# A change to a kernel

A Trainium2 kernel in Tile for eight cores. Each change is traced through the code before it is run; then its result is given, and at the end why.

## The inputs

From the reference program:

~~~python
D_MODEL = 1024
BATCH = 1
SEQ = 256
DEPTH = 2
N_MIXERS = 3
D_FF = 2816
RMS_EPS = 1e-6
S5_WIDTH = D_MODEL
S5_GROUP = 16
S5_GROUPS = S5_WIDTH // S5_GROUP
S5_STATE = 64
S5_CHUNK = 128
S5_DT_MIN = 1e-3
S5_DT_MAX = 1e-1
SB_HEAD_DIM = 64
SB_HEADS = D_MODEL // SB_HEAD_DIM
SB_BLOCK = 128
LRU_WIDTH = D_MODEL
LRU_BLOCK_WIDTH = 256
LRU_BLOCKS = LRU_WIDTH // LRU_BLOCK_WIDTH
LRU_CONV = 4
LRU_C = 8.0
N_S5 = len(range(0, DEPTH, N_MIXERS))
N_SB = len(range(1, DEPTH, N_MIXERS))
N_LRU = len(range(2, DEPTH, N_MIXERS))
kernel_name = "hybrid_s5_stickbreak_rglru_macaron"
~~~

The reference program's inputs, by name, type and shape, before any split over the cores:

~~~text
x: bfloat16 [1, 256, 1024]
ffn1_norm: bfloat16 [2, 1024]
ffn1_w_in: bfloat16 [2, 1024, 5632]
ffn1_w_out: bfloat16 [2, 2816, 1024]
mix_norm: bfloat16 [2, 1024]
ffn2_norm: bfloat16 [2, 1024]
ffn2_w_in: bfloat16 [2, 1024, 5632]
ffn2_w_out: bfloat16 [2, 2816, 1024]
final_norm: bfloat16 [1024]
s5_w_in: bfloat16 [1, 1024, 1024]
s5_lam_re: bfloat16 [1, 64, 64]
s5_lam_im: bfloat16 [1, 64, 64]
s5_log_dt: bfloat16 [1, 64]
s5_b_re: bfloat16 [1, 64, 64, 16]
s5_b_im: bfloat16 [1, 64, 64, 16]
s5_c_re: bfloat16 [1, 64, 16, 64]
s5_c_im: bfloat16 [1, 64, 16, 64]
s5_d: bfloat16 [1, 1024]
s5_w_out: bfloat16 [1, 1024, 2048]
sb_w_qkv: bfloat16 [1, 1024, 3072]
sb_w_out: bfloat16 [1, 1024, 1024]
lru_w_in: bfloat16 [0, 1024, 2048]
lru_conv_w: bfloat16 [0, 4, 1024]
lru_conv_b: bfloat16 [0, 1024]
lru_w_a: bfloat16 [0, 4, 256, 256]
lru_b_a: bfloat16 [0, 4, 256]
lru_w_x: bfloat16 [0, 4, 256, 256]
lru_b_x: bfloat16 [0, 4, 256]
lru_lambda: bfloat16 [0, 1024]
lru_w_out: bfloat16 [0, 1024, 1024]
~~~

## The kernel

This version passes the check below. Parts that the changes do not touch are left out, as marked.

~~~python
import math
from concourse import mybir
import concourse.bass as bass
AF = mybir.ActivationFunctionType
ALU = mybir.AluOpType
AX = mybir.AxisListType
BF = mybir.dt.bfloat16
F32 = mybir.dt.float32
ALL = ("core_a", "core_b", "hbm")
D = 1024
EPS = 1e-6
HT = 128
NEG = -1.0e30
MAGIC = 12582912.0
E_ = mybir.EngineType
ENG = {E_.PE, E_.SP, E_.DVE, E_.Activation, E_.Pool}
def input_shard_spec():
    return {
        "x": (None, None, ALL),
        "ffn1_norm": (None, ALL),
        "ffn2_norm": (None, ALL),
        "mix_norm": (None, ALL),
        "final_norm": (ALL,),
        "ffn1_w_out": (None, ALL, None),
        "ffn2_w_out": (None, ALL, None),
        "s5_w_in": (None, None, ALL),
        "s5_lam_re": (None, ALL, None),
        "s5_lam_im": (None, ALL, None),
        "s5_log_dt": (None, ALL),
        "s5_b_re": (None, ALL, None, None),
        "s5_b_im": (None, ALL, None, None),
        "s5_c_re": (None, ALL, None, None),
        "s5_c_im": (None, ALL, None, None),
        "s5_d": (None, ALL),
        "sb_w_out": (None, None, ALL),
    }
def kernel(tc, ins, outs):
    nc = tc.nc
    out = outs[0]
    DEP = mybir.DependencyInfo(mybir.DependencyClass.Sync, mybir.DependencyReason.DATA)
    def after(later, earlier):
        if earlier is not None:
            tc.add_manual_dep(later.ins, earlier.ins.name, DEP, reason="pace loads")
    with tc.sbuf_pool(name="cst", bufs=1) as cp, tc.sbuf_pool(name="wrk", bufs=2) as wp, tc.psum_pool(
        name="ps", bufs=1
    ) as pp, tc.manual_schedule(engines=ENG):
        def sb(shape, dt, name):
            return cp.tile(shape, dt, name=name)
        def tmp(shape, dt, name, bufs=2):
            return wp.tile(shape, dt, name=name, tag=name, bufs=bufs)
        def big(shape, name):
            n = math.prod(shape[1:])
            t = wp.tile([128, 264], F32, name=name, tag="big", bufs=11)[:, :n]
            if len(shape) == 3:
                return t.rearrange("p (a b) -> p a b", a=shape[1])
            if len(shape) == 4:
                return t.rearrange("p (a b c) -> p a b c", a=shape[1], b=shape[2])
            return t
        def ps_mm(shape=(128, 2, 128), dt=F32):
            return pp.tile(list(shape), dt, name="mm", tag="mm", bufs=3)
        def ps_pt(shape=(128, 4, 128), dt=F32):
            return pp.tile(list(shape), dt, name="pt", tag="pt", bufs=2)
        def ps_sm(shape=(128, 128), dt=F32):
            return pp.tile(list(shape), dt, name="sm", tag="sm", bufs=2)
        def ps_st(shape=(128, 128), dt=F32):
            return pp.tile(list(shape), dt, name="st", tag="st", bufs=1)
        names = ["x"]
        for nm in ("f0", "s5", "f1", "f2", "sb", "f3"):
            names += [nm + "_p", nm + "_h"]
        hnames = ["x"] + [nm + "_h" for nm in ("f0", "s5", "f1", "f2", "sb", "f3")]
        rx = {}
        for n in names:
            for s in range(2):
                rx[n, s] = sb([128, 8, HT], BF, f"rx_{n}_{s}")
        rs = {}
        rse = {}
        for n in hnames:
            for s in range(2):
                rse[n, s] = sb([128, 9, 1], F32, f"rs_{n}_{s}")
                rs[n, s] = rse[n, s][:, 0:8]
                if n == "x":
                    nc.vector.memset(rse[n, s][:, 8], EPS)
        nsem = len(rx) + len(rs)
        xin = sb([128, 2, 128], BF, "xin")
        gb1 = sb([128, 2], BF, "gb1")
        gb = sb([128, 8], BF, "gb")
        G_F1, G_MX, G_F2, G_FIN = 0, 2, 4, 6
        nc.scalar.dma_start(out=xin[:], in_=ins["x"][0].rearrange("(s t) f -> t s f", s=2))
        pid = nc.sync.partition_id()
        with nc.allow_non_contiguous_dma(reason="small"):
            nc.scalar.dma_start(out=gb1[:], in_=ins["ffn1_norm"].rearrange("l p -> p l"))
        ones = sb([128, 128], F32, "ones")
        nc.vector.memset(ones[:], 1.0)
        dz = sb([128, 512], BF, "dz")
        nc.vector.memset(dz[:], 0.0)
        identf = sb([128, 128], F32, "identf")
        nc.gpsimd.affine_select(
            out=identf[:], in_=ones[:], compare_op=ALU.is_equal, fill=0.0, base=0, pattern=[[-1, 128]], channel_multiplier=1
        )
        identb = sb([128, 128], BF, "identb")
        nc.vector.tensor_copy(identb[:], identf[:])
        onesb = sb([128, 1], BF, "onesb")
        nc.vector.memset(onesb[:], 1.0 / D)
        nhalf = sb([128, 1], F32, "nhalf")
        nc.vector.memset(nhalf[:], -0.5)
        gf = sb([128, 8], F32, "gf")
        gh = sb([128, 8], F32, "gh")
        gx = sb([128, 1], F32, "gx")
        dum = sb([128, 1], F32, "dum")
        def table(func):
            nc.scalar.activation(out=dum[:], in_=nhalf[:], func=func)
        def warm(ps, n, w=512):
            for _ in range(n):
                nc.tensor.matmul(ps[:, 0:w], lhsT=dz[:, 0:128], rhs=dz[:, 0:w], start=True, stop=True)
        win, wout = [], []
        for i in range(3):
            win.append(sb([128, 2, 8, 352], BF, f"win{i}"))
            wout.append(sb([128, 3, D], BF, f"wout{i}"))
        win.append(win[0])
        wout.append(wout[0])
        s5win = sb([128, 8, 128], BF, "s5win")
        s5wout = sb([128, 2, 8, 128], BF, "s5wout")
        wqkv = sb([128, 3, 8, 128], BF, "wqkv")
        sbwo = sb([128, 8, 128], BF, "sbwo")
        wsrc = [
            (ins["ffn1_w_in"], ins["ffn1_w_out"], 0),
            (ins["ffn2_w_in"], ins["ffn2_w_out"], 0),
            (ins["ffn1_w_in"], ins["ffn1_w_out"], 1),
            (ins["ffn2_w_in"], ins["ffn2_w_out"], 1),
        ]
        def ld_win(i, g, h):
            w, _, l = wsrc[i]
            return nc.sync.dma_start(
                out=win[i][:, g, 4 * h : 4 * h + 4, :],
                in_=w[l, 512 * h : 512 * h + 512, bass.ds(pid * 352 + 2816 * g, 352)].rearrange("(k p) f -> p k f", p=128),
            )
        def ld_wout(i, part):
            _, w, l = wsrc[i]
            if part == 0:
                return nc.sync.dma_start(
                    out=wout[i][:, 0:2, :], in_=w[l, 0:256, :].rearrange("(k p) f -> p k f", p=128)
                )
            return nc.sync.dma_start(out=wout[i][0:96, 2, :], in_=w[l, 256:352, :])
        def ld_cols(dst, src):
            return nc.sync.dma_start(out=dst, in_=src.rearrange("(k p) f -> p k f", p=128))
        def loads_ffn(i):
            return [(lambda g=g, h=h: ld_win(i, g, h)) for g in range(2) for h in range(2)] + [
                (lambda p=p: ld_wout(i, p)) for p in range(2)
            ]
# ... lines 150 to 156 left out
        BL = sb([128, 2, 4, 4, 2, 16], BF, "p_BL")
        WX = sb([128, 2, 4, 4, 128], BF, "p_WX")
        def small_a():
            with nc.allow_non_contiguous_dma(reason="small"):
                for g in range(2):
                    nc.scalar.dma_start(
                        out=ldt[64 * g : 64 * g + 64, :],
                        in_=ins["s5_log_dt"][0].rearrange("(k g) -> g k", g=2)[g][None, :].broadcast_to([64, 4]),
                    )
                nc.scalar.dma_start(out=lre[:], in_=ins["s5_lam_re"][0].rearrange("(k g) s -> (g s) k", g=2))
                nc.scalar.dma_start(out=lim[:], in_=ins["s5_lam_im"][0].rearrange("(k g) s -> (g s) k", g=2))
        def small_b():
            with nc.allow_non_contiguous_dma(reason="small"):
                for t, n in ((cre, "s5_c_re"), (cim, "s5_c_im")):
                    nc.gpsimd.dma_start(
                        out=t[:], in_=ins[n][0].rearrange("g h s -> (g h) s").unsqueeze(1).broadcast_to([128, 2, 64])
                    )
        def small_c():
            with nc.allow_non_contiguous_dma(reason="small"):
                nc.sync.dma_start(out=bre[:], in_=ins["s5_b_re"][0].rearrange("(k g) s h -> (g s) k h", g=2))
                nc.sync.dma_start(out=bim[:], in_=ins["s5_b_im"][0].rearrange("(k g) s h -> (g s) k h", g=2))
        def small_d():
            with nc.allow_non_contiguous_dma(reason="small"):
                nc.sync.dma_start(out=gb[:, 2:4], in_=ins["mix_norm"].rearrange("l p -> p l"))
                nc.sync.dma_start(out=gb[:, 4:6], in_=ins["ffn2_norm"].rearrange("l p -> p l"))
                nc.sync.dma_start(out=gb[:, 6:7], in_=ins["final_norm"].rearrange("(p o) -> p o", o=1))
                nc.sync.dma_start(
                    out=growb[:], in_=ins["final_norm"].rearrange("(o p) -> o p", o=1).broadcast_to([128, 128])
                )
                nc.sync.dma_start(out=gb[:, 7:8], in_=ins["s5_d"][0].rearrange("(p o) -> p o", o=1))
# ... lines 187 to 192 left out
        def pool_consts():
            for lo, n, st_ in ((0, 5, 1), (5, 8, 4), (13, 9, 32)):
                nc.gpsimd.iota(
                    it[:, lo : lo + n],
                    pattern=[[st_, n]],
                    base=0,
                    channel_multiplier=0,
                    allow_small_or_imprecise_dtypes=True,
                )
        def pool_consts1():
            nc.gpsimd.memset(WX[:, 1].rearrange("p b c d -> p (b c d)"), 0.0)
        def pool_consts2():
            nc.gpsimd.affine_select(
                out=mk[:], in_=ones[:, 0:8], compare_op=ALU.is_ge, fill=0.0, base=0, pattern=[[-16, 8]], channel_multiplier=1
            )
            nc.gpsimd.affine_select(
                out=mk[:], in_=mk[:], compare_op=ALU.is_ge, fill=0.0, base=15, pattern=[[16, 8]], channel_multiplier=-1
            )
            nc.gpsimd.memset(dec[:], 0.0)
        def gains():
            nc.vector.tensor_copy(gf[:, 0:2], gb1[:])
            nc.vector.tensor_copy(gf[:, 2:8], gb[:, 2:8])
            nc.vector.tensor_scalar(gh[:], gf[:], 0.5, None, ALU.mult)
        queue = []
        def ld_s5wout(v):
            return ld_cols(s5wout[:, v], ins["s5_w_out"][0, :, bass.ds(pid * 128 + D * v, 128)])
        L1, L2, L3 = loads_ffn(1), loads_ffn(2), loads_ffn(3)
        def ld_qkv(v):
            return ld_cols(wqkv[:, v], ins["sb_w_qkv"][0, :, bass.ds(pid * 128 + D * v, 128)])
        queue += [lambda: ld_s5wout(1), L1[0], lambda: ld_s5wout(0)] + L1[1:] + L2[:4]
        queue += [lambda: ld_qkv(0)] + L2[4:] + [L3[0], lambda: ld_qkv(1), L3[1], lambda: ld_qkv(2), L3[2]]
        queue += [lambda: ld_cols(sbwo[:], ins["sb_w_out"][0])] + L3[3:]
        def pace(gate, n):
            for _ in range(n):
                if queue:
                    after(queue.pop(0)(), gate)
        groups = [list(range(8))]
        with tc.collective(
            replica_groups=groups, shared_outs=[t[:] for t in rx.values()] + [t[:] for t in rs.values()], sems=nsem
        ) as cc:
            sems = list(cc.sems)
            def allgather(dst, src):
                sem = sems.pop(0)
                inc = cc.remote_dma_broadcast_einops(dst, src, remote_sem=sem, repeat="R p f -> S p R f")
                cc.wait_inc(sem, inc, acquire=[dst])
            def alltoall(dst, src):
                sem = sems.pop(0)
                inc = cc.remote_dma_broadcast_einops(dst, src, remote_sem=sem, rearrange="R p S f -> S p R f")
                cc.wait_inc(sem, inc, acquire=[dst])
            hP = [None, None]
            hgP = [None, None]
            rstd = [None, None]
            rb = [None, None]
            sqs = [None, None]
            def fin_a(s, dve=False):
                sq = tmp([128, HT], BF, "sq")
                if dve:
                    i = nc.vector.tensor_tensor(out=sq[:], in0=hP[s][:], in1=hP[s][:], op=ALU.mult)
                else:
                    i = nc.scalar.activation(out=sq[:], in_=hP[s][:], func=AF.Square)
                sqs[s] = sq
                return i
            def fin_b(s, name):
                st = ps_st()
                nc.tensor.matmul(st[:, 0:1], lhsT=sqs[s][:], rhs=onesb[:], start=True, stop=True)
                ms = sb([128, 1], F32, f"ms_{name}_{s}")
                i = nc.vector.tensor_copy(ms[:], st[:, 0:1])
                allgather(rs[name, s], ms[:])
                return i
            def fin_c(s, gnext):
                if gnext is not None:
                    t = tmp([128, HT], F32, "hgP", 4)
                    nc.scalar.activation(out=t[:], in_=hP[s][:], func=AF.Copy, scale=gf[:, gnext : gnext + 1])
                    hgP[s] = t
            rstf = [None, None]
            def stats(s, name, dt=BF, mid=None, both=False):
                a = tmp([128, 1], F32, "st_a", 4)
                nc.vector.tensor_reduce(out=a[:], in_=rse[name, s][:, :, 0], op=ALU.add, axis=AX.X)
                if mid:
                    mid()
                r = tmp([128, 1], dt, "rstd" if dt == F32 else "rstdb", 4)
                nc.gpsimd.tensor_tensor(out=r[:], in0=a[:], in1=nhalf[:], op=ALU.pow)
                rstd[s] = r
                if both:
                    r = tmp([128, 1], F32, "rstd", 4)
                    nc.gpsimd.tensor_tensor(out=r[:], in0=a[:], in1=nhalf[:], op=ALU.pow)
                    rstf[s] = r
            def bcast_mm(s, st=None):
                st = st or ps_st()
                nc.tensor.matmul(
                    st[:],
                    lhsT=rstd[s][:].broadcast_to([128, 128]),
                    rhs=(identf if rstd[s].dtype == F32 else identb)[:],
                    start=True,
                    stop=True,
                )
                return st
            def bcast_r(s, st=None, act=False):
                st = st or bcast_mm(s)
                t = tmp([128, HT], F32, "rb", 4)
                if act:
                    nc.scalar.copy(t[:], st[:])
                else:
                    nc.vector.tensor_copy(t[:], st[:])
                rb[s] = t
            class FFN:
                def __init__(self, i, src, name, gcur, gnext, tiles=None):
                    self.i, self.src, self.name, self.gcur, self.gnext = i, src, name, gcur, gnext
                    self.tiles = tiles or {}
                    self.act = [None, None]
                    self.part = {}
                    self.pairs = {}
                def mm(self, s, c, gs=(0, 1), ks=range(8), bc=None):
                    m = 128 if c < 2 else 96
                    if (s, c) not in self.tiles:
                        self.tiles[s, c] = ps_mm() if c < 2 else (ps_mm((128, 128)), ps_sm())
                    ps = self.tiles[s, c]
                    hall = rx[self.src, s]
                    for g in gs:
                        o_ = ps[g][:m] if type(ps) is tuple else ps[:m, g, :]
                        for k in ks:
                            if bc is not None and k == 5:
                                self.bc = bcast_mm(bc)
                            nc.tensor.matmul(
                                o_,
                                lhsT=win[self.i][:, g, k, 128 * c : 128 * c + m],
                                rhs=hall[:, k, :],
                                start=k == 0,
                                stop=k == 7,
                                skip_group_check=True,
                            )
                def ev_a(self, s, c, mid=None, mid1=None):
                    if self.act[s] is None:
                        self.act[s] = tmp([128, 3, HT], BF, "act", 3)
                    m = 128 if c < 2 else 96
                    tv = tmp([128, 2, HT], BF, "tv", 4)
                    ps = self.tiles[s, c]
                    sl = tmp([128, HT], BF, "sl", 4)
                    def silu():
                        nc.scalar.activation(out=sl[:m], in_=tv[:m, 0, :], func=AF.Silu)
                    if c < 2:
                        nc.vector.tensor_tensor(
                            out=tv[:m], in0=ps[:m], in1=rb[s][:m].unsqueeze(1).broadcast_to([m, 2, HT]), op=ALU.mult
                        )
                        if mid1:
                            mid1()
                        silu()
                    else:
                        for g in range(2):
                            i_ = ps[g][:m] if type(ps) is tuple else ps[:m, g, :]
                            nc.vector.tensor_tensor(out=tv[:m, g], in0=i_, in1=rb[s][:m], op=ALU.mult)
                            if g == 0:
# ... lines 345 to 348 left out
                def ev_b(self, s, c):
                    m = 128 if c < 2 else 96
                    sl, tv = self.part[s, c]
                    nc.vector.tensor_tensor(out=self.act[s][:m, c, :], in0=sl[:m], in1=tv[:m, 1, :], op=ALU.mult)
                def out(self, s, mid=None, act_all=False, hook=None, pts=None, midj=3, mids=None, dve_b=1, split=False, jo=(0, 2, 4, 6, 1, 3, 5, 7)):
                    snd = tmp([128, 8, HT], BF, "psend", 2)
                    p7 = None if pts or act_all or not split else ps_sm()
                    pts = pts or [ps_pt((128, 2, 128)), ps_pt((128, 2, 128)), ps_mm(), ps_mm()]
                    def om(j, ks):
                        for k in ks:
                            kk = 128 if k < 2 else 96
                            nc.tensor.matmul(
                                p7[:] if p7 is not None and j == 7 else pts[j // 2][:, j % 2, :],
                                lhsT=wout[self.i][:kk, k, 128 * j : 128 * j + 128],
                                rhs=self.act[s][:kk, k, :],
                                start=(k == 0 and (j % 2 == 0 or (j == 7 and p7 is not None))),
                                stop=k == 2,
                                skip_group_check=True,
                            )
# ... lines 368 to 375 left out
                    for b in range(4):
# ... lines 377 to 384 left out
                        elif act_all or b != dve_b:
                            last = nc.scalar.copy(o_, pts[b][:])
                        else:
                            last = nc.vector.tensor_copy(o_, pts[b][:])
                            if hook and p7 is None:
# ... lines 390 to 392 left out
                def sum2(self, s, extra):
                    r = rx[self.name + "_p", s]
                    ps = self.sps = ps_sm()
                    for i, e in enumerate(extra):
                        nc.tensor.matmul(ps[:], lhsT=identb[:], rhs=e[:], start=i == 0, stop=False)
                    for k in range(8):
                        nc.tensor.matmul(ps[:], lhsT=identb[:], rhs=r[:, k, :], start=False, stop=k == 7)
                    return ps
                def send2(self, s, ps):
                    send = tmp([128, HT], BF, "send", 4)
                    nc.vector.tensor_scalar(send[:], ps[:], gh[:, self.gcur : self.gcur + 1], None, ALU.mult)
                    return send
                def pair(self, s):
                    r = rx[self.name + "_p", s]
                    p = tmp([128, 4, HT], BF, "pair", 2)
                    nc.vector.tensor_tensor(out=p[:], in0=r[:, 0:4, :], in1=r[:, 4:8, :], op=ALU.add)
                    self.pairs[s] = p
                def sum_t(self, s):
# ... lines 411 to 427 left out
                def sum_h(self, s, dve, mid=None):
                    h = tmp([128, HT], F32, "hP", 4)
                    nc.vector.scalar_tensor_tensor(
                        out=h[:], in0=self.sps[:], scalar=0.5, in1=hP[s][:], op0=ALU.mult, op1=ALU.add
                    )
                    hP[s] = h
                    if mid:
                        mid()
                    return fin_a(s, dve)
                def sum_a(self, s, early=False):
                    r = rx[self.name + "_p", s]
                    ps = self.sps = ps_sm()
# ... lines 440 to 444 left out
                    gcur = self.gcur
                    self.early = early
                    if early:
                        self.sum_h(s, True)
                    send = tmp([128, HT], BF, "send", 4)
                    i = nc.vector.scalar_tensor_tensor(
                        out=send[:], in0=ps[:], scalar=gh[:, gcur : gcur + 1], in1=hgP[s][:], op0=ALU.mult, op1=ALU.add
                    )
                    if early:
                        i = fin_b(s, self.name + "_h")
                    allgather(rx[self.name + "_h", s][:], send[:])
                    return i
                def sum_b(self, s, dve=False):
                    if not self.early:
                        self.sum_h(s, dve)
                    fin_c(s, self.gnext)
                def first(self, prev_a, prev_b, early=True, pre=False, nostats=False, prev_p=None):
                    if not pre:
                        if not nostats:
                            stats(0, self.src)
                        self.mm(0, 0)
                    self.mm(0, 1, (0,), bc=0)
                    bcast_r(0, self.bc)
                    self.mm(0, 1, (1,))
                    self.ev_a(0, 0, mid1=prev_p)
                    self.ev_a(0, 1)
                    if early:
                        self.mm(0, 2, (0,))
                        self.ev_b(0, 0)
                        prev_a(None)
                        self.ev_b(0, 1)
                        self.mm(0, 2, (1,))
                        prev_h, prev_c = prev_b
                        self.ev_a(0, 2, prev_h)
                        self.ev_b(0, 2)
                        prev_c()
                    else:
                        prev_a(lambda: (self.ev_b(0, 0), self.ev_b(0, 1)))
                        self.mm(0, 2)
                        prev_h, prev_c = prev_b
                        self.ev_a(0, 2, prev_h)
                        self.ev_b(0, 2)
                        prev_c()
                def rest(self, prev_fin, n, midj=3, sdt=BF):
                    pace(self.out(0, mid=prev_fin, hook=lambda: stats(1, self.src)), n[0])
                    self.mm(1, 0)
                    self.mm(1, 1, (0,), bc=1)
                    bcast_r(1, self.bc)
                    self.mm(1, 1, (1,))
                    self.ev_a(1, 0, mid1=lambda: self.pair(0))
                    self.ev_a(1, 1)
                    self.mm(1, 2, (0,))
                    self.ev_b(1, 0)
                    self.sum_a(0)
                    self.ev_b(1, 1)
                    self.mm(1, 2, (1,))
                    self.ev_a(1, 2, lambda: pace(self.sum_h(0, False), 1))
                    self.ev_b(1, 2)
                    fin_c(0, self.gnext)
                    nm = self.name + "_h"
                    pace(self.out(1, mid=lambda: fin_b(0, nm), hook=lambda: stats(0, nm, sdt), midj=midj), n[1])
# ... lines 506 to 522 left out
                def sumx_h(self, s):
                    allgather(rx[self.name + "_h", s][:], self.snd[:])
                def sumx_r(self, s):
                    h = tmp([128, HT], F32, "hP", 4)
                    nc.scalar.activation(out=h[:], in_=self.sps[:], func=AF.Copy, scale=0.5)
                    hP[s] = h
                    t = tmp([128, HT], F32, "hgP", 4)
                    nc.scalar.activation(
                        out=t[:], in_=self.sps[:], func=AF.Copy, scale=gh[:, self.gnext : self.gnext + 1]
                    )
                    hgP[s] = t
# ... lines 534 to 571 left out
                def tail_fin(self, n):
                    i = fin_b(1, self.name + "_h")
                    pace(i, n)
                    return i
            S = {}
            def s5_setup_pre():
                V = nc.vector
# ... lines 579 to 582 left out
                V.tensor_tensor(out=t2[:], in0=lim[:], in1=lim[:], op=ALU.mult)
                V.tensor_tensor(out=t1[:], in0=t1[:], in1=t2[:], op=ALU.add)
                V.reciprocal(inv[:], t1[:])
                ivr = sb([128, 4], F32, "p_ivr")
# ... lines 587 to 590 left out
            def s5_setup_0(m0, m1):
                V = nc.vector
# ... lines 593 to 600 left out
                V.tensor_tensor(out=xr[:], in0=lre[:], in1=dt[:], op=ALU.mult)
                V.tensor_scalar(xb[:], xi[:], MAGIC, MAGIC, ALU.add, ALU.subtract)
                xm = sb([128, 5, 4], F32, "p_xm")
                V.tensor_tensor(
# ... lines 605 to 620 left out
                m0()
                V.tensor_scalar(a[:, 1], a[:, 0], 0.25, None, ALU.add)
                m1()
                V.tensor_scalar(b[:], a[:], MAGIC, MAGIC, ALU.add, ALU.subtract)
                V.tensor_tensor(out=a[:], in0=a[:], in1=b[:], op=ALU.subtract)
                tr = sb([128, 2, 22, 4], F32, "p_tr")
# ... lines 627 to 629 left out
            def s5_setup_1(part):
                V = nc.vector
# ... lines 632 to 640 left out
                if part == -1:
                    lr, li = S["lr"], S["li"]
                    t = S["q"] = [sb([128, 4], F32, f"p_q{i}") for i in range(4)]
                    stt(out=t[0][:], in0=lr[:, 1], scalar=-1.0, in1=ivr[:], op0=ALU.add, op1=ALU.mult)
                    stt(out=t[1][:], in0=lr[:, 1], scalar=-1.0, in1=ivi[:], op0=ALU.add, op1=ALU.mult)
                    V.tensor_tensor(out=t[2][:], in0=li[:, 1], in1=ivi[:], op=ALU.mult)
                    V.tensor_tensor(out=t[3][:], in0=li[:, 1], in1=ivr[:], op=ALU.mult)
                    return
                lr, li, t = S["lr"], S["li"], S["q"]
                if part == 1:
                    qr = sb([128, 4], F32, "p_qr")
                    qi = sb([128, 4], F32, "p_qi")
                    V.tensor_tensor(out=qr[:], in0=t[0][:], in1=t[2][:], op=ALU.add)
                    V.tensor_tensor(out=qi[:], in0=t[3][:], in1=t[1][:], op=ALU.subtract)
                    qrb = qr[:].unsqueeze(1).broadcast_to(sh)
# ... lines 656 to 665 left out
                V.tensor_tensor(out=ber[:], in0=c[0][:], in1=c[1][:], op=ALU.subtract)
                V.tensor_tensor(out=bei[:], in0=c[2][:], in1=c[3][:], op=ALU.add)
            def s5_bb(i):
                sh4 = [128, 4, 4, 16]
                if i == 0:
                    S["bw"] = [big(sh4, f"bb{n}") for n in range(4)]
                a = S["ber" if i in (0, 2) else "bei"][:].unsqueeze(3).broadcast_to(sh4)
                b = (bre if i in (0, 3) else bim)[:].unsqueeze(1).broadcast_to(sh4)
                nc.gpsimd.tensor_tensor(out=S["bw"][i], in0=a, in1=b, op=ALU.mult)
            def s5_setup_2(part, gs=(0, 1)):
                V = nc.vector
                w = S["bw"]
                for g in gs:
                    q = slice(64 * g, 64 * g + 64)
                    if part == 1:
                        i = V.tensor_tensor(out=BL[q, 0, :, :, g, :], in0=w[0][q], in1=w[1][q], op=ALU.subtract)
                    else:
                        i = V.tensor_tensor(out=BL[q, 1, :, :, g, :], in0=w[2][q], in1=w[3][q], op=ALU.add)
                return i
            def s5_setup_n():
                nc.scalar.activation(out=S["sinp"][:, 1], in_=S["sinp"][:, 0], func=AF.Copy, scale=-1.0)
            def s5_setup_t(part):
                V = nc.gpsimd
                tr, mag = S["tr"], S["mag"]
                shp = [128, 4, 9, 8]
                def A(i):
                    return tr[:, i, 13:22].rearrange("p a k -> p k a").unsqueeze(3).broadcast_to(shp)
                def B(i):
                    return tr[:, i, 5:13].rearrange("p b k -> p k b").unsqueeze(2).broadcast_to(shp)
                def v(x):
                    return x.rearrange("p k (a b) -> p k a b", b=8)
                if part == 0:
# ... lines 698 to 701 left out
                    V.tensor_tensor(out=t[1][:], in0=A(1), in1=B(0), op=ALU.mult)
                    V.tensor_tensor(out=v(S["sinp"][:, 0]), in0=t[0][:], in1=t[1][:], op=ALU.add)
                    return
                t, cos = S.get("te"), S.get("cos")
# ... lines 706 to 709 left out
                elif part == 4:
                    V.tensor_tensor(out=v(cos[:]), in0=t[0][:], in1=t[1][:], op=ALU.subtract)
                else:
                    for j in range(2):
                        nc.scalar.copy(
# ... lines 715 to 718 left out
            def s5_setup_m():
                par = sb([128, 2], F32, "p_par")
                km = sb([128, 4], F32, "p_km")
                nc.vector.tensor_reduce(out=par[:], in_=mk[:].rearrange("p (k q) -> p q k", q=2), op=ALU.add, axis=AX.X)
                nc.vector.tensor_reduce(out=km[:], in_=mk[:].rearrange("p (k q) -> p k q", q=2), op=ALU.add, axis=AX.X)
                S.update(par=par, km=km)
            wxp = []
            def s5_setup_b(j):
                pt = (ps_mm if j else ps_sm)([128, 4, 128], BF)
                for t in range(4):
                    nc.tensor.transpose(pt[:, t, :], BL[:, j, 3 - t].rearrange("p k g h -> p (k g h)"), identb[:])
                S["pc", j] = sb([128, 4, 128], BF, f"p_pc{j}")
                return nc.scalar.copy(S["pc", j][:], pt[:])
            def s5_wx(j, k, act=False):
                q = slice(32 * k, 32 * k + 32)
                if act:
                    nc.scalar.copy(WX[q, j, :, k, :], S["pc", j][q])
                else:
                    nc.vector.tensor_copy(WX[q, j, :, k, :], S["pc", j][q])
            def s5_setup_dd():
                dd = sb([128, 128], BF, "p_dd")
                nc.vector.tensor_scalar(dd[:], identb[:], gf[:, 7:8], None, ALU.mult)
                S["dd"] = dd
            cms = []
            def s5_setup_cm(js=(0, 1)):
                for j in js:
                    c = (cre, cim)[j]
                    cm = sb([128, 2, 64], BF, f"p_cm{j}")
                    nc.vector.tensor_tensor(
                        out=cm[:], in0=c[:], in1=S["par"][:].unsqueeze(2).broadcast_to([128, 2, 64]), op=ALU.mult
                    )
                    cms.append(cm)
            def s5_setup_c():
                pt = ps_mm([128, 2, 128], BF)
                for j in range(2):
                    nc.tensor.transpose(pt[:, j, :], cms[j][:].rearrange("p a b -> p (a b)"), identb[:])
                ct = sb([128, 2, 4, 32], BF, "p_CT")
                nc.scalar.copy(ct[:].rearrange("p j a b -> p j (a b)"), pt[:])
                CT = [ct[:, j] for j in range(2)]
                nct = sb([128, 4, 32], BF, "p_nct")
                S["CT"], S["nct"] = CT, nct
            def s5_setup_nc():
                nc.scalar.activation(out=S["nct"][:], in_=S["CT"][1], func=AF.Copy, scale=-1.0)
# ... lines 762 to 775 left out
            def s5_k_ev():
                KD = S["KD"] = sb([128, 4, 128], BF, "p_KD")
                for k in range(4):
                    m = slice(32 * k, 32 * k + 32)
                    nc.scalar.activation(
                        out=KD[:, :, m], in_=S["pk"][:, :, m], func=AF.Copy, scale=S["km"][:, k : k + 1]
                    )
            def s5_d_ops(h, part, P_):
                CT = S["CT"]
                if "VV" not in S:
                    S["VV"] = sb([128, 2, 4, 4, 32], BF, "p_VV")
                VV = S["VV"]
# ... lines 788 to 793 left out
                nct = S["nct"][:].unsqueeze(1).broadcast_to(sv)
                a, b = (ct[0], ct[1]) if part == 0 else (nct, ct[0])
                return [
                    lambda: P_.tensor_tensor(out=v[0], in0=lrv, in1=a, op=ALU.mult),
# ... lines 798 to 804 left out
            def s5_u_mm(s, src, mid=None):
                hall = rx[src, s]
                ps = ps_sm() if s else ps_pt((128, 128))
                for k in range(8):
                    if k == 4 and mid:
                        mid()
                    nc.tensor.matmul(ps[:], lhsT=s5win[:, k, :], rhs=hall[:, k, :], start=k == 0, stop=k == 7)
                ups[s] = ps
            def s5_u_ev(s):
                u = tmp([128, 4, 32], BF, "u")
                nc.vector.tensor_tensor(
                    out=u[:].rearrange("p t c -> p c t"),
                    in0=ups[s][:].rearrange("p (c t) -> p c t", t=4),
                    in1=rb[s][:].rearrange("p (c t) -> p c t", t=4),
                    op=ALU.mult,
                )
                us[s] = u
# ... lines 822 to 838 left out
            def s5_xa(s, wrap=None):
# ... lines 840 to 852 left out
                def fin():
                    nc.vector.tensor_tensor(out=xi[:, :, :, 1:33], in0=a, in1=b, op=ALU.add)
                if wrap:
                    wrap(fin)
                else:
                    fin()
                xis[s] = xi
            def s5_xz():
                xis[0] = big([128, 2, 4, 33], "xs")
                nc.vector.memset(xis[0][:, :, :, 0], 0.0)
            def s5_xs(s):
                xi = xis[s]
                w = big([128, 2, 4, 33], "wst")
                nc.vector.tensor_tensor_scan(
                    w[:].rearrange("p a b c -> p (a b c)"),
                    S["dec"][:].rearrange("p a b -> p (a b)"),
                    xi[:].rearrange("p a b c -> p (a b c)"),
                    0.0,
                    ALU.mult,
                    ALU.add,
                )
                ws[s] = w
# ... lines 875 to 890 left out
            def s5_y_k(s):
                u = us[s]
                py = pys[s] = ps_mm([128, 4, 32])
                for d in range(4):
                    nc.tensor.matmul(
                        py[:, d:4, :], lhsT=S["KD"][:, d, :], rhs=u[:, 0 : 4 - d, :], start=d == 0, stop=False, skip_group_check=True
                    )
            def s5_y(s, name):
# ... lines 899 to 917 left out
                if s == 0:
                    allgather(rx[name + "_p", s][:], z[:])
                else:
                    zl.append(z)
                return i
            zl = []
            lastps = [None]
            def s5_out(s, name, gcur, mid=None):
                zall = rx[name + "_p", s]
                ps = [ps_mm((128, 128)), ps_sm()]
                for v in (1, 0):
                    for k in range(8):
                        nc.tensor.matmul(
                            ps[v][:], lhsT=s5wout[:, v, k, :], rhs=zall[:, k, :], start=k == 0, stop=k == 7
                        )
                tg = tmp([128, HT], F32, "tg")
                nc.scalar.activation(out=tg[:], in_=ps[1][:], func=AF.Tanh, scale=0.5)
                if mid:
                    mid()
                t1 = tmp([128, HT], F32, "t1")
                nc.vector.scalar_tensor_tensor(
                    out=t1[:], in0=tg[:], scalar=1.0, in1=ps[0][:], op0=ALU.add, op1=ALU.mult
                )
                send = tmp([128, HT], BF, "send", 4)
                i = nc.vector.scalar_tensor_tensor(
                    out=send[:], in0=t1[:], scalar=gh[:, gcur : gcur + 1], in1=hgP[s][:], op0=ALU.mult, op1=ALU.add
                )
                allgather(rx[name + "_h", s][:], send[:])
                lastps[0] = t1
            def s5_out_b(s, gnext):
                h = tmp([128, HT], F32, "hP", 4)
                nc.vector.scalar_tensor_tensor(
                    out=h[:], in0=lastps[0][:], scalar=0.5, in1=hP[s][:], op0=ALU.mult, op1=ALU.add
                )
                hP[s] = h
                fin_a(s)
                if gnext is not None:
                    fin_c(s, gnext)
# ... lines 956 to 959 left out
            zer = sb([128, 256], F32, "zer")
            nc.gpsimd.memset(zer[:], 0.0)
            mneg = sb([128, 128], BF, "mneg")
            def att_setup():
                nc.gpsimd.tensor_scalar(grow[:], growb[:], 0.5, None, ALU.mult)
                nc.gpsimd.tensor_scalar(ident2[:], identb[:], 2.0, None, ALU.mult)
                m = sb([128, 128], F32, "mnegf")
                nc.gpsimd.memset(m[:], NEG)
                nc.gpsimd.affine_select(
                    out=m[:], in_=m[:], compare_op=ALU.is_ge, fill=0.0, base=0, pattern=[[1, 128]], channel_multiplier=-1
                )
                nc.gpsimd.tensor_copy(mneg[:], m[:])
                for (s_, hd_), kp in kps.items():
                    nc.gpsimd.memset(kp[:, 128 * (s_ + 1) : 128 * (s_ + 1) + 1], 1.0)
            qk = [None, None]
            def att_qk(s, src, vs=(0, 1), bc=None):
                hall = rx[src, s]
                if qk[s] is None:
                    qk[s] = (ps_mm((128, 128)), ps_pt((128, 128)))
                for v in vs:
                    for k in range(8):
                        if bc == (v, k):
                            bcs["q"] = bcast_mm(s)
                        nc.tensor.matmul(
                            qk[s][v][:], lhsT=wqkv[:, v, k, :], rhs=hall[:, k, :], start=k == 0, stop=k == 7
                        )
            def att_v(s, src):
                hall = rx[src, s]
                pv = ps_sm()
                for k in range(8):
                    nc.tensor.matmul(pv[:], lhsT=hall[:, k, :], rhs=wqkv[:, 2, k, :], start=k == 0, stop=k == 7)
                pvs[s] = pv
            pvs = [None, None]
            def att_v_ev(s):
                nc.scalar.activation(out=vt[:, s, :], in_=pvs[s][:], func=AF.Copy, scale=rstf[s][:])
            def att_qk_ev(s):
                bcast_r(s, bcs["q"])
                q = tmp([128, HT], BF, "qT")
                nc.vector.tensor_tensor(out=q[:], in0=qk[s][0][:], in1=rb[s][:], op=ALU.mult)
                nc.vector.tensor_tensor(
                    out=kT[:, 128 * s : 128 * s + 128], in0=qk[s][1][:], in1=rb[s][:], op=ALU.mult
                )
                qT[s] = q
# ... lines 1003 to 1008 left out
            def att_m(s):
                nk = 128 * (s + 1)
                for hd in range(2):
                    pl = pls[s, hd] = ps_mm([128, 256])
                    nc.tensor.matmul(
                        pl[:, nk - 128 : nk], lhsT=identb[:], rhs=mneg[:], start=True, stop=False, skip_group_check=True
                    )
# ... lines 1016 to 1033 left out
            def att_s(s, hd):
                att_p(s, hd)
                att_w(s, hd)
            def att_p(s, hd):
                nk = 128 * (s + 1)
                kp, sg = aw[s, hd]
                P = tmp([128, 256], BF, "P")
                nc.vector.tensor_tensor_scan(
                    P[:, 0:nk][:, ::-1], kp[:, 1 : nk + 1][:, ::-1], zer[:, 0:nk], 1.0, ALU.mult, ALU.add
                )
                aw[s, hd].append(P)
            def att_w(s, hd):
                nk = 128 * (s + 1)
                kp, sg, P = aw[s, hd]
                w = tmp([128, 256], BF, "w", 4)
                nc.vector.tensor_tensor(out=w[:, 0:nk], in0=sg[:, 0:nk], in1=P[:, 0:nk], op=ALU.mult)
                wts[s].append(w)
            def att_o(s, name, mid=None):
# ... lines 1052 to 1057 left out
                for hd in range(2):
                    o_, i_ = wT[:, hd * nb : hd * nb + nb, :], pt[hd][:, 0:nb, :]
                    if hd == 0:
                        nc.vector.tensor_copy(o_, i_)
                    else:
                        nc.scalar.copy(o_, i_)
                if mid:
# ... lines 1065 to 1081 left out
            def att_out(s, name, gcur, mid=None):
# ... lines 1083 to 1089 left out
                i = nc.vector.scalar_tensor_tensor(
                    out=send[:], in0=ps[:], scalar=gf[:, gcur : gcur + 1], in1=hgP[s][:], op0=ALU.mult, op1=ALU.add
                )
                allgather(rx[name + "_h", s][:], send[:])
                lastps[0] = ps
            def att_out_b(s, gnext, fc=False, dve=False):
                h = tmp([128, HT], F32, "hP", 4)
                nc.vector.tensor_tensor(out=h[:], in0=lastps[0][:], in1=hP[s][:], op=ALU.add)
                hP[s] = h
                fin_a(s, dve)
                if fc:
                    fin_c(s, gnext)
            def final(s, src):
                hall = rx[src, s]
                o_ = out[0, 128 * s : 128 * s + 128, :].rearrange("t (k f) -> t k f", k=8)
                oo = tmp([128, 8, 128], BF, "oo", 2)
                na = 3
                nc.scalar.activation(out=oo[:, 0:na], in_=hall[:, 0:na], func=AF.Copy, scale=rstd[s][:])
                nc.vector.tensor_scalar(oo[:, na:8], hall[:, na:8], rstd[s][:], None, ALU.mult)
                def go(gate):
                    after(nc.sync.dma_start(out=o_[:, na:8], in_=oo[:, na:8]), gate)
                    (nc.sync if s == 0 else nc.scalar).dma_start(out=o_[:, 0:na], in_=oo[:, 0:na])
                return go
            hl = [None, None]
            def hilo(s, v):
                hi = sb([128, HT], BF, f"hi{v}{s}")
                lo = sb([128, HT], BF, f"lo{v}{s}")
                nc.gpsimd.tensor_copy(hi[:], hP[s][:])
                nc.gpsimd.tensor_tensor(out=lo[:], in0=hP[s][:], in1=hi[:], op=ALU.subtract)
                hl[s] = [hi, lo]
            small_a()
            table(AF.Exp)
            wps = ps_st((128, 512))
            warm(wps, 4)
            nc.vector.memset(BL[:], 0.0)
            nc.vector.memset(WX[:, 0].rearrange("p b c d -> p (b c d)"), 0.0)
            nc.vector.tensor_copy(gx[:], gb1[:, 0:1])
            gl = loads_ffn(0)
            for f in gl[:2]:
                f()
            pts = []
            for s in range(2):
                pt = ps_sm([128, 128], BF)
                nc.tensor.transpose(pt[:], xin[:, s, :], identb[:])
                send = tmp([128, HT], BF, "send", 4)
                snd1 = nc.vector.tensor_scalar(send[:], pt[:], gx[:], None, ALU.mult)
                allgather(rx["x", s][:], send[:])
                pts.append(pt)
            warm(wps, 3)
            x2 = []
            for s in range(2):
                sq = tmp([128, HT], BF, "sq")
                t = sb([128, HT], BF, f"x2_{s}")
                nc.vector.tensor_scalar(t[:], pts[s][:], 2.0, None, ALU.mult)
                nc.vector.scalar_tensor_tensor(out=sq[:], in0=t[:], scalar=0.25, in1=t[:], op0=ALU.mult, op1=ALU.mult)
                sqs[s] = sq
                x2.append(t)
            wps = ps_mm((128, 512))
            for s in range(2):
                ms1 = fin_b(s, "x")
            after(gl[2](), ms1)
            warm(wps, 4)
            gl[3]()
            gl[4]()
            small_c()
            gl[5]()
            small_d()
            ld_cols(s5win[:], ins["s5_w_in"][0])
            pool_consts()
            pool_consts1()
            pool_consts2()
            for n in hnames[1:]:
                for s in range(2):
                    nc.gpsimd.memset(rse[n, s][:, 8], EPS)
            f0 = FFN(0, "x", "f0", G_MX, G_F2)
            f0.tiles = {(0, c): (ps_pt((128, 2, 128)) if c < 2 else ps_sm((128, 2, 128))) for c in range(3)}
            for c in range(3):
                f0.tiles[1, c] = ps_mm()
            stats(0, "x")
            stats(1, "x")
            small_b()
            s5_setup_pre()
            for c in range(3):
                f0.mm(0, c, (0,))
            f0.mm(1, 0, (0,))
            f0.mm(1, 1, (0,))
            bc0 = bcast_mm(0)
            f0.mm(1, 2, (0,))
            bc1 = bcast_mm(1, ps_sm())
            s5_setup_0(lambda: bcast_r(0, bc0), lambda: bcast_r(1, bc1))
            for c in range(3):
                f0.mm(0, c, (1,), range(4))
            for c in range(3):
                f0.mm(0, c, (1,), range(4, 8))
            s5_setup_t(0)
            f0.ev_a(0, 0)
            f0.ev_a(0, 1)
            s5_setup_1(0)
            f0.ev_b(0, 0)
            f0.mm(1, 0, (1,))
            f0.ev_a(0, 2, lambda: f0.ev_b(0, 1))
            s5_setup_1(-1)
            f0.ev_b(0, 2)
            s5_setup_1(1)
            s5_setup_1(2)
            s5_bb(0)
            s5_bb(1)
            o0 = [ps_pt((128, 2, 128)), ps_pt((128, 2, 128)), ps_sm((128, 2, 128)), ps_sm((128, 2, 128))]
            pace(f0.out(0, pts=o0, jo=range(8)), 2)
            f0.mm(1, 1, (1,))
            f0.ev_a(1, 0)
            s5_bb(2)
            s5_bb(3)
            f0.mm(1, 2, (1,))
            f0.ev_a(1, 1)
            gains()
            f0.ev_b(1, 0)
            s5_setup_m()
            f0.ev_b(1, 1)
            f0.ev_a(1, 2)
            s5_setup_cm((0,))
            f0.ev_b(1, 2)
            s5_setup_cm((1,))
            s5_setup_2(1, (0,))
            s5_setup_t(1)
            s5_setup_t(2)
            s5_setup_t(4)
            fin_b1 = {}
            fin1 = {}
            def f0_sum(s):
                ps = f0.sum2(s, [x2[s]])
                sq = tmp([128, HT], BF, "sq")
                nc.scalar.activation(out=sq[:], in_=ps[:], func=AF.Square, scale=0.5)
                sqs[s] = sq
                send = f0.send2(s, ps)
                def fin(res=True):
                    fin_b1[s] = fin_b(s, "f0_h")
                    allgather(rx["f0_h", s][:], send[:])
                    if res:
                        fin_res()
                def fin_res():
                    sqf = tmp([128, HT], F32, "sqf")
                    nc.scalar.activation(out=sqf[:], in_=ps[:], func=AF.Copy, scale=0.5)
                    hP[s] = sqf
# ... lines 1234 to 1246 left out
            dv.extend(s5_d_ops(0, 0, nc.vector))
            dp.extend(s5_d_ops(1, 0, nc.gpsimd) + s5_d_ops(1, 1, nc.gpsimd) + s5_d_ops(0, 1, nc.gpsimd))
            pace(s5_setup_b(1), 1)
            fin1[0, "r"]()
            s5_setup_nc()
            stats(0, "f0_h")
            for k in range(2):
                s5_wx(0, k)
            s5_wx(1, 2, True)
            for i in range(4):
                dp.pop(0)()
            bcs = {}
            s5_u_mm(0, "f0_h", lambda: bcs.update(a=bcast_mm(0, ps_pt((128, 128)))))
            bcast_r(0, bcs["a"])
            s5_wx(0, 2)
            s5_u_ev(0)
            s5_wx(0, 3)
            s5_wx(1, 0)
            s5_wx(1, 1)
            s5_xz()
            s5_wx(1, 3, True)
            dv.pop(0)()
            f0_sum(1)
            s5_setup_n()
            s5_x_mm(0)
            fin1[1]()
            pace(fin_b1[1], 3)
            s5_setup_t(3)
            table(AF.Gelu_apprx_tanh)
            dp.pop(0)()
            dp.pop(0)()
            s5_xa(0, lambda f: (s5_setup_dd(), stats(1, "f0_h", mid=f)))
            s5_k_mm()
            wp_ = ps_pt((128, 512))
            warm(wp_, 1)
            s5_u_mm(1, "f0_h", lambda: bcs.update(b=bcast_mm(1)))
            bcast_r(1, bcs["b"], True)
            s5_k_ev()
            warm(wp_, 2)
            fin_c(0, G_F2)
            fin_c(1, G_F2)
            for f in dp:
                f()
            s5_xs(0)
            dv.pop(0)()
            s5_xu(0, lambda: s5_u_ev(1))
            dv.pop(0)()
            s5_x_mm(1)
            s5_y_k(0)
            pace(s5_y(0, "s5"), 3)
            s5_y_k(1)
            warm(wp_, 5)
            s5_xa(1)
            s5_xs(1)
            s5_xu(1)
            s5_out(0, "s5", G_F2)
            pace(s5_y(1, "s5"), 0)
            warm(wp_, 3)
            s5_out_b(0, G_F1 + 1)
            table(AF.Silu)
            pace(fin_b(0, "s5_h"), 3)
            allgather(rx["s5_p", 1][:], zl[0][:])
            warm(ps_mm((128, 512)), 2)
            f1 = FFN(1, "s5_h", "f1", G_F1 + 1, G_MX + 1)
            f1.first(lambda m: s5_out(1, "s5", G_F2, m), (lambda: s5_out_b(1, None), lambda: fin_c(1, G_F1 + 1)), early=False)
            f1.rest(lambda: fin_b(1, "s5_h"), (2, 1))
            att_setup()
            hilo(0, "a")
            f2 = FFN(2, "f1_h", "f2", G_MX + 1, G_F2 + 1)
            f2.first(
                lambda m: f1.sum_a(1), (lambda: pace(f1.sum_h(1, False), 1), lambda: fin_c(1, f1.gnext)), nostats=True, prev_p=lambda: f1.pair(1)
            )
            f2.rest2(lambda: f1.tail_fin(0), (1, 1, 1))
            table(AF.Sigmoid)
            att_qk(0, "f2_h", bc=(0, 6))
            att_qk_ev(0)
            att_m(0)
            att_l(0)
            att_p(0, 0)
            att_p(0, 1)
            f2.sumx(1, True)
            att_v(0, "f2_h")
            att_v_ev(0)
            att_w(0, 0)
            att_w(0, 1)
            pace(att_o(0, "sb", lambda: f2.tail_fin(0)), 1)
            f2.sumx_r(1)
            stats(1, "f2_h", both=True)
            att_qk(1, "f2_h", bc=(1, 7))
            att_qk_ev(1)
            att_m(1)
            att_out(0, "sb", G_F2 + 1)
            att_l(1, lambda: att_out_b(0, G_FIN, False, False))
            att_v(1, "f2_h")
            att_v_ev(1)
            fin_c(0, G_FIN)
            warm(ps_mm((128, 512)), 1)
            att_p(1, 0)
            pace(fin_b(0, "sb_h"), 1)
            att_p(1, 1)
            att_w(1, 0)
            att_w(1, 1)
            f3 = FFN(3, "sb_h", "f3", G_FIN, None)
            warm(ps_mm((128, 512)), 2)
            stats(0, "sb_h")
            f3.mm(0, 0, (0,))
            pace(att_o(1, "sb", lambda: f3.mm(0, 0, (1,))), 1)
            table(AF.Silu)
            pace(None, 99)
            f3.mm(0, 1, (0,))
            bcast_r(0)
            f3.mm(0, 1, (1,))
            f3.ev_a(0, 0)
            f3.ev_a(0, 1)
            f3.ev_b(0, 0)
            f3.ev_b(0, 1)
            f3.mm(0, 2, (0,))
            def f3_mid():
                f3.mm(0, 2, (1,), range(3))
                att_out(1, "sb", G_F2 + 1)
                att_out_b(1, G_FIN, False)
                f3.mm(0, 2, (1,), range(3, 8))
            f3.tiles[0, 2] = (f3.tiles[0, 2][0], ps_mm((128, 128)))
            f3.ev_a(0, 2, f3_mid)
            f3.ev_b(0, 2)
            fin_c(1, G_FIN)
            f3.rest_last(lambda: fin_b(1, "sb_h"), lambda: (hilo(0, "b"), hilo(1, "b")))
            stats(0, "f3_h", F32)
            warm(ps_mm((128, 512)), 5)
            gate1 = f3.sum_t(1)
            fn = final(0, "f3_h")
            fn(gate1)
            stats(1, "f3_h", F32)
            final(1, "f3_h")(None)
~~~

## The check

Each version is built for the chip and then run in the instruction-level simulator with its race detector on. The run must end, and the outputs must be finite and agree with the reference within bounds. A version can fail by a data race, a semaphore race, a deadlock, NaN or inf, wrong values, a read of memory that it has not written, or a refusal by the build. The simulator fills memory that was never written with NaN and refuses most reads of bytes that still belong to an earlier tile. Tile gives a tile its slot at its first write; tiles of one tag take their slots in the order in which the code first writes them, while other ready work may be reordered; a deadlock over slots is found when the kernel is built.

## Change 1, to the kernel above

~~~diff
--- before.py
+++ after.py
@@ -78,8 +78,6 @@
             for s in range(2):
                 rse[n, s] = sb([128, 9, 1], F32, f"rs_{n}_{s}")
                 rs[n, s] = rse[n, s][:, 0:8]
-                if n == "x":
-                    nc.vector.memset(rse[n, s][:, 8], EPS)
         nsem = len(rx) + len(rs)
         xin = sb([128, 2, 128], BF, "xin")
         gb1 = sb([128, 2], BF, "gb1")
@@ -266,10 +264,15 @@
                     hgP[s] = t
             rstf = [None, None]
             def stats(s, name, dt=BF, mid=None, both=False):
+                early = name in ("x", "f0_h")
                 a = tmp([128, 1], F32, "st_a", 4)
-                nc.vector.tensor_reduce(out=a[:], in_=rse[name, s][:, :, 0], op=ALU.add, axis=AX.X)
+                nc.vector.tensor_reduce(out=a[:], in_=rse[name, s][:, 0 : 8 if early else 9, 0], op=ALU.add, axis=AX.X)
                 if mid:
                     mid()
+                if early:
+                    b = tmp([128, 1], F32, "st_b", 4)
+                    nc.vector.tensor_scalar(b[:], a[:], EPS, None, ALU.add)
+                    a = b
                 r = tmp([128, 1], dt, "rstd" if dt == F32 else "rstdb", 4)
                 nc.gpsimd.tensor_tensor(out=r[:], in0=a[:], in1=nhalf[:], op=ALU.pow)
                 rstd[s] = r
@@ -1158,9 +1161,6 @@
             pool_consts()
             pool_consts1()
             pool_consts2()
-            for n in hnames[1:]:
-                for s in range(2):
-                    nc.gpsimd.memset(rse[n, s][:, 8], EPS)
             f0 = FFN(0, "x", "f0", G_MX, G_F2)
             f0.tiles = {(0, c): (ps_pt((128, 2, 128)) if c < 2 else ps_sm((128, 2, 128))) for c in range(3)}
             for c in range(3):
@@ -1311,6 +1311,9 @@
             f1.first(lambda m: s5_out(1, "s5", G_F2, m), (lambda: s5_out_b(1, None), lambda: fin_c(1, G_F1 + 1)), early=False)
             f1.rest(lambda: fin_b(1, "s5_h"), (2, 1))
             att_setup()
+            for n in hnames[2:]:
+                for s in range(2):
+                    nc.gpsimd.memset(rse[n, s][:, 8], EPS)
             hilo(0, "a")
             f2 = FFN(2, "f1_h", "f2", G_MX + 1, G_F2 + 1)
             f2.first(
~~~

### Trace

1. The diff, in order.
- Hunk 1 drops the VectorE memset of `rse["x", s][:, 8]` to EPS, for s = 0 and 1.
- Hunk 2 adds `early` to `stats`. For "x" and "f0_h" the reduce covers columns 0..7, and a new `tensor_scalar` adds EPS into a `[128, 1]` F32 tile of the new tag `st_b`, 4 slots. Other names reduce columns 0..8.
- Hunk 3 drops the GpSimd memsets of column 8 for `hnames[1:]`, which stood before f0.
- Hunk 4 adds GpSimd memsets of column 8 for `hnames[2:]`, after `f1.rest(...)` and `att_setup()`.

2. Names. `hnames` is x, f0_h, s5_h, f1_h, f2_h, sb_h, f3_h. `hnames[1:]` gave 6 names, 12 memsets; `hnames[2:]` gives 5 names, 10 memsets. The names left out, x and f0_h, are exactly those in `early`. The set of names is consistent; position still needs checking.

3. Early path for x. `stats(0, "x")` reads `rse["x", 0][:, 0:8, 0]`, 8 columns. Their writer is `allgather(rs[name, s], ms[:])` in `fin_b(s, "x")`, with a wait that acquires that destination. Column 8 is not read. Does the sum keep its value? It was the 8 partial means plus 1e-6 in one reduce; now 1e-6 is added afterwards, the same in F32 up to rounding. This closes.

4. Operands of the new instruction: `nc.vector.tensor_scalar(b[:], a[:], EPS, None, ALU.add)` has one SBUF F32 input, an fp32 immediate and an F32 SBUF output. The Trainium skill, on VectorE, allows a scalar as an instruction immediate. `a` is written by the reduce just before on the same engine. The skill says the drain there does not make such a read safe and a semaphore is needed; Tile tracks that dependency and emits the wait. The Pool `pow` then reads `b` through `a = b`, also tracked.

5. `mid` in `stats(1, "f0_h", mid=f)`: `f` is the `fin` add in `s5_xa`, issued between the reduce and the new add. It writes `xi`, not `a`. Tag `st_b` is allocated at stats(0, x), stats(1, x), stats(0, f0_h), stats(1, f0_h): 4 tiles for 4 slots, so no reuse. Growth is a few small tiles. Nothing fails here.

6. First write of the x and f0_h tiles. Each is its own named tile in the `bufs=1` pool, so no slot is shared. Without the memset, the collective becomes the writer of columns 0..7, and column 8 of these four tiles is never read. This closes too.

7. Non-early names: does every `stats` call come after the memset of hunk 4? The calls in code order after f0_h begin with `f1 = FFN(1, "s5_h", "f1", ...)`. `f1.first(..., early=False)` leaves `pre=False` and `nostats=False`, so it runs `stats(0, self.src)`, which is `stats(0, "s5_h")`. `early` is False, hence the reduce reads `rse["s5_h", 0][:, 0:9, 0]`, column 8 included.

8. Writers of `rse["s5_h", 0][:, 8]` before that point. Hunk 3 removed the old one. `fin_b(0, "s5_h")` sends into `rs["s5_h", 0]`, which is `rse[...][:, 0:8]`, columns 0..7 only. The new memset stands after `f1.first` and `f1.rest`. The left-out lines are unseen, but no printed line writes column 8 in between.

9. Could reordering bring the memset forward? `tc.manual_schedule(engines=ENG)` names all five engines, Pool among them. Tile records dependencies as traced, so a memset traced after the reduce is a write after a read and must wait for it. The memset therefore cannot supply EPS to the earlier reduce, nor race with it.

10. Further reads of the same kind. `f1.rest` passes `hook=lambda: stats(1, self.src)`, s5_h for s = 1, and later `hook=lambda: stats(0, nm, sdt)`, f1_h for s = 0. The hook calls inside `out` are partly left out. `nostats=True` in `f2.first` agrees with stats(0, "f1_h") belonging to `f1.rest`. From `f2.rest2` on (f1_h for s = 1, f2_h, sb_h, f3_h) the memset precedes the calls.

11. Consequence of step 7: 128 partitions × 4 bytes never written are summed with 8 good values. The bytes are filled with NaN, so `a`, `rstd` and every later activation of f1 would be NaN if the run continued. The unwritten read comes first, and NaN is its result.

12. Forecast: the early path and its new tag hold. The certain fault, on every schedule, is the `stats(0, "s5_h")` reduce over column 8 before any write, since the memset was placed after f1. A read of memory never written is expected, with NaN as the next possible label.

Verdict before the run: it reads memory that it has not written, or goes out of bounds (chance of passing: 3 in 100).

### Result

The version read memory that it had not written, or went out of bounds.

~~~text
concourse.bass_interp.WorkerFailure: Worker process crashed during simulation: 1 (exit code 1), 3 (exit code 1), 4 (exit code 1), 6 (exit code 1), 7 (exit code 1)
Worker 1 raised RuntimeError: Attempt to read data for sbuf tensor rs_s5_h_0_135 (id: 36) accessed memory that's partially uninitialized
(The other workers' errors are in this exception's `raised`, and on stderr.)
~~~

## Trying a fix

Steps 7 and 8 hold: `rs_s5_h_0_135` in worker 1's message is `rse["s5_h", 0]`, whose column 8 has no earlier writer. `stats(1, "s5_h")` and `stats(0, "f1_h")` inside `f1.rest` share the slip. Moving the loop before `fin_b(0, "s5_h")` supplies all three.

~~~diff
--- before.py
+++ after.py
@@ -1303,4 +1303,7 @@
             pace(s5_y(1, "s5"), 0)
             warm(wp_, 3)
+            for n in hnames[2:]:
+                for s in range(2):
+                    nc.gpsimd.memset(rse[n, s][:, 8], EPS)
             s5_out_b(0, G_F1 + 1)
             table(AF.Silu)
@@ -1312,7 +1315,4 @@
             f1.rest(lambda: fin_b(1, "s5_h"), (2, 1))
             att_setup()
-            for n in hnames[2:]:
-                for s in range(2):
-                    nc.gpsimd.memset(rse[n, s][:, 8], EPS)
             hilo(0, "a")
             f2 = FFN(2, "f1_h", "f2", G_MX + 1, G_F2 + 1)
~~~

The ten memsets now precede every nine-column reduce, and Tile makes each reduce wait for its Pool memset. They write only column 8, while the broadcasts write columns 0 to 7, so the two do not overlap. No tile or slot is added. The x and f0_h path stays as changed, and the run had already reached s5_h. The remaining risk is a later fault that the crash hid, which seems small. Chance of passing: 93 in 100.

The patched version passed the check.

The pass confirms that the moved memsets cure the fault: every reduce over nine columns now follows the write of its column 8 (the patched version was not run on a chip). The patch gives up part of the delay, since all ten memsets stand ahead of f1. Only "s5_h" and "f1_h" call for that; the loop could be split and the f2_h, sb_h and f3_h memsets left after `att_setup()`, which was not tried. That `out` calls the hooks rests partly on left-out lines.

## Why change 1 failed

The deciding rule, that unwritten memory may as a rule not be read, comes from the check's description. Before the change, the memset loop over `hnames[1:]` stood ahead of f0, so column 8 was written before any of these reduces.

A chip would be harmed too (not run): by the code, whatever bytes column 8 held would enter the mean square in place of 1e-6 and reach `rstd`.

The trace in hindsight. The forecast was right, and steps 7 and 8 decided it. The counts hold: 12 GpSimd memsets before, 10 after, and 4 tiles of `st_b` in 4 slots. Step 8 rested partly on left-out lines, as it said; the result settles that none of them wrote column 8 in time. Step 10's f1_h read through `hook` also leans on left-out lines of `out`, and no message shown names it; the patched version places its memset before `f1.rest` as well. Step 9's ordering of the later memset was argued from Tile's dependency tracking; the result agrees that the memset did not come first.

To carry over. When an initialising write to a spare column is moved later, list every reader of that column in traced order, including those reached through hooks and method calls such as `first` and `rest`, and check that each follows the new place or another write of the column, or no longer reads the column.
